# A change to a kernel

A Trainium2 kernel in raw Bass. Each change is traced through the code before it is run; then its result is given, and at the end why.

## The inputs

From the reference program:

~~~python
D_MODEL = 1024
BATCH = 1
SEQ = 256
DEPTH = 2
HEAD_DIM = 64
GDN_WIDTH = 3 * D_MODEL // 8
CONV_WIDTH = D_MODEL // 4
FOX_WIDTH = D_MODEL - GDN_WIDTH - CONV_WIDTH
MIX_WIDTH = GDN_WIDTH + CONV_WIDTH + FOX_WIDTH
GDN_HEADS = GDN_WIDTH // HEAD_DIM
FOX_HEADS = FOX_WIDTH // HEAD_DIM
GDN_SHORT_CONV = 4
GDN_CHUNK = 64
CONV_KERNEL = 31
FOX_BLOCK = 128
FFN_DENSE = ((8 * D_MODEL // 3 + 127) // 128) * 128
N_EXPERTS = 8
TOP_K = 2
FFN_EXPERT = 7 * D_MODEL // 2
MOE_BLOCK = 128
N_DENSE = (DEPTH + 1) // 2
N_MOE = DEPTH // 2
DEEPNORM_ALPHA = (2 * DEPTH) ** 0.25
DEEPNORM_BETA = (8 * DEPTH) ** -0.25
LN_EPS = 1e-5
NORM_EPS = 1e-6
IN_SIZES = (GDN_WIDTH, GDN_WIDTH, GDN_WIDTH, GDN_HEADS, GDN_HEADS, GDN_WIDTH,
            2 * CONV_WIDTH,
            FOX_WIDTH, FOX_WIDTH, FOX_WIDTH, FOX_HEADS)
IN_COLS = sum(IN_SIZES)
GRID_W = 64
CTX_LEN = 256
N_MIXERS = 4
Q_BLOCK = 128
ROPE_BASE = 10000.0
EPS = 1e-6
NEG_INF = -1e30
GQA_HEADS = 16
GQA_KV_HEADS = 4
def setup_inputs(seed=0):
    out = dict(first_inputs(seed))
    for name, value in second_inputs(seed + 1).items():
        if name != "x":
            out[name + "_2"] = value
    return out
def setup_inputs(seed=0):
    import zlib
    import numpy as np
    out = dict(_drawn_inputs(seed))
    spreads = {}
    factors = {'mix_scale': 3.266,
     'gdn_norm_w': 4.116,
     'cnv_dw_b': 5.077,
     'cnv_ln_g': 4.997,
     'cnv_ln_b': 8.0,
     'norm1_g_2': 8.0,
     'norm2_g_2': 6.481,
     'ffn_conv_b_2': 7.099,
     'gqa_q_norm_g_2': 8.0,
     'gqa_k_norm_g_2': 8.0,
     'mla_q_norm_g_2': 8.0,
     'mla_kv_norm_g_2': 8.0,
     'final_norm_g_2': 2.787}
    for name, (base, spread) in spreads.items():
        noise = np.random.default_rng([zlib.crc32(name.encode()), seed]).standard_normal(out[name].shape)
        drawn = base * np.exp(spread * noise) if base else spread * noise
        out[name] = jnp.asarray(drawn.astype(out[name].dtype))
    for name, factor in factors.items():
        out[name] = (out[name] * factor).astype(out[name].dtype)
    return out
~~~

## The kernel

This version passes the check below. Parts that the changes do not touch are left out, as marked.

~~~python
from contextlib import ExitStack
import numpy as np
import concourse.bass as bass
from concourse import mybir
P = 128
F32 = mybir.dt.float32
ALU = mybir.AluOpType
ACT = mybir.ActivationFunctionType
AX = mybir.AxisListType.X
D = 1024
T = 256
TT = T // P
KD = D // P
# ... lines 14 to 19 left out
NE = 8
# ... lines 21 to 26 left out
SLOT = 16
RING = 6
NBANK = 4
STAGES_A = [("in0", 25, 8), ("out0", 8, 8), ("up0", 2 * KF, 8), ("down0", 8, KF), ("in1", 25, 8), ("out1", 8, 8)]
BR = 32
NDYN = 15
# ... lines 33 to 35 left out
PK = 4
NPART = KE // PK
CK = 4
# ... lines 39 to 45 left out
def plan():
    size, source = {}, {}
    for array, group in (("a", STAGES_A), ("b", STAGES_B)):
        at = 0
        for name, n, k in group:
            size[name] = n, k
            source[name] = array, at
            at += -(-n * k // SLOT)
        source[array] = at
    tile, slot, src, free = {}, {}, [], []
    t = done = 0
    for name in ORDER:
        slot[name] = len(src)
        if name == "moe":
            continue
        if ":" in name:
            name, first, last = name.split(":")
            array, at = source[name]
            for g in range(int(first), int(last)):
                slot[name, g] = len(src)
                done += 1
                src += [(array, at + 3 * g + j) for j in range(3)]
                free += [("ada_done", done)] * 3
            continue
        n, k = size[name]
        array, at = source[name]
        slots = -(-n * k // SLOT)
        src += [(array, at + j) for j in range(slots)]
        tile[name] = t
        free += [("tile_done", t + min(n * k - 1, SLOT * j + SLOT - 1) // k + 1) for j in range(slots)]
        t += n
    return tile, slot, src, free, source["a"], source["b"]
TILE, SLOT0, SOURCE, FREE, N_A, N_B = plan()
def moe_phases():
    ups = [(part, i) for part in range(NPART) for i in range(PK)]
    out = []
    for n, ph in enumerate(ups):
        out.append(ph)
        if n >= PK and n % PK == 0 or n == len(ups) - 1:
            out += [((n - 1) // PK, PK + i) for i in range(PK)]
    return out
PHASES = moe_phases()
PH_CHUNKS = [KD // CK if i < PK else PK // CK for _, i in PHASES]
CHUNKS = [(ph, st) for ph, n in enumerate(PH_CHUNKS) for st in range(n)]
NCH = len(CHUNKS)
DOWN_AT = [sum(1 for _, i in PHASES[:ph] if i >= PK) for ph in range(len(PHASES))]
GATHERS = [(k, at, w) for k in range(KD) for at, w in ((0, 512), (512, 256))]
def ends_phase(c):
    return c >= 0 and CHUNKS[c][1] == PH_CHUNKS[CHUNKS[c][0]] - 1
def up_index(ph):
    part, i = PHASES[ph]
    return PK * part + i
def flips_first(c):
    part, i = PHASES[CHUNKS[c][0]]
    return i == PK and PHASES[CHUNKS[c][0] - 1] == (part, PK - 1)
def columns(parts):
    at, out = 0, {}
    for name, n in parts:
        out[name] = at
        at += n
    return out, at
PV_PARTS = []
for _l in range(2):
    PV_PARTS += [(f"conv{_l}", 36), (f"mix{_l}", 8), (f"dw{_l}", 62), (f"dwb{_l}", 2), (f"clg{_l}", 2), (f"clb{_l}", 2),
                 (f"gnorm{_l}", 1), (f"lmg{_l}", 8), (f"lmb{_l}", 8), (f"lfg{_l}", 8), (f"lfb{_l}", 8)]
for _l in range(2):
    PV_PARTS += [(f"adab{_l}", 48), (f"n1g{_l}", 8), (f"n2g{_l}", 8), (f"fcw{_l}", 3 * 44), (f"fcb{_l}", 44)]
PV_PARTS += [("gqg", 1), ("gkg", 1), ("mqg", 3), ("mkg", 2), ("fing", 8)]
PV, NPV = columns(PV_PARTS)
CST_PARTS = [("ident", P), ("ones", P), ("triT", P), ("triS", P), ("m0", P), ("half0", P), ("half1", P), ("blk", P),
             ("tri", P), ("neg", P)] + [(f"m{k}T", P) for k in range(6)] + [
             ("rot64", P), ("rot96", P), ("cos64", T), ("sin64", T), ("cos96", T), ("sin96", T)]
CST, NCST = columns(CST_PARTS)
FOX_PAIRS = [(h, t, t + 1) for h in range(0, H1, 2) for t in range(TT)]
GQA_PAIRS = [(h, t, 2 if t < 2 else 4) for h in range(0, QH, 2) for t in range(4)]
MLA_PAIRS = [(h, t, 4) for h in range(0, QH, 2) for t in range(TT)]
def build(nc, ws_a, ws_moe, ws_b, xT, ctxT, cT, pvec, prow, wsmall, wrouter, cst_d, out):
    with ExitStack() as ctx:
        sems = {}
        def sem(name):
            if name not in sems:
                sems[name] = ctx.enter_context(nc.semaphore(name))
            return sems[name]
        def sb(name, shape, dtype=F32):
            return ctx.enter_context(nc.sbuf_tensor(name, shape, dtype))
        ring = sb("ring", [P, RING * SLOT * P])
        X = sb("X_sb", [P, 2, KD, T])
        Y = sb("Y", [P, 2, KD, T])
        MIX = sb("MIX", [P, 2, KD, T])
        arena = sb("arena", [P, 22272])
        cst = sb("cst_sb", [P, NCST])
        pv = sb("pv", [P, NPV])
        pr = sb("pr", [P, 2, 24])
        wsm = sb("wsm", [P, 2, KD, 18])
        wrt = sb("wrt", [P, KD, NE])
        cvec = sb("cvec", [P, KD, 2])
# ... lines 142 to 146 left out
        def arena_at(at, n):
            return arena[:, at:at + n]
# ... lines 149 to 217 left out
        over = route[:, 64:120].rearrange("p (e k) -> p e k", e=NE)
        past = route[:, 120:240].rearrange("p (b e) -> p b e", b=NDYN)
# ... lines 220 to 248 left out
        mring = [ring[:, 0:8192], arena_at(0, 8192)]
        CB = [ap.rearrange("p (j c) -> p j c", j=NDYN)
              for ap in (ring[:, 8192:8192 + NDYN * 256], arena_at(8192, NDYN * 256), arena_at(12032, NDYN * 256))]
# ... lines 252 to 259 left out
        ws_up = ws_moe.rearrange("(e s) p (w c) -> s w p e c", e=NE, w=2)
        ws_dn = ws_moe.rearrange("(e s) p c -> s p e c", e=NE)
# ... lines 262 to 264 left out
                .rearrange("p (g f) -> p g f", g=2)
        def yrows(b):
            return (Yf[:, 2 * b * D:2 * (b + 1) * D] if b < 2 else Xf[:, 0:2 * D]).rearrange("p (g c) -> p g c", g=2)
        def acc(b):
            return (P0[:, 2 * b:2 * b + 2] if b < 2 else P1[:, 0:2])[:, :, 0:2 * P]
        SQH = arena_at(0, 4096).rearrange("p (k c) -> p k c", k=KD)
        ysum = rstd[:, T:2 * T]
        ln_eps, rms_eps = stat[:, 20:21], stat[:, 21:22]
        neg_gain = {name: small[:, 544 + 8 * j:552 + 8 * j] for j, name in enumerate(("lmg0", "lfg0", "lmg1", "lfg1"))}
        YN = Mf[:, 0:2048].rearrange("p (k t) -> p k t", k=KD)
        eid = sb("eid", [P, 16], mybir.dt.int32)
        class Count:
            def __init__(self, eng, own):
                self.eng, self.own, self.taken, self.made = eng, sem(own), {}, {}
            def take(self, name, n=1):
                self.taken[name] = self.taken.get(name, 0) + n
                self.eng.wait_ge(sem(name), self.taken[name])
            def link(self, ins, name=None):
                s = sem(name) if name else self.own
                self.made[s.name] = self.made.get(s.name, 0) + 1
                ins.then_inc(s, 1)
                self.eng.wait_ge(s, self.made[s.name])
        def tile_ready(eng, i):
            eng.wait_ge(sem("tile_done"), i + 1)
        def evac(i, b):
            return sem(f"evacuated{b}")
        def tile_out(ins, i):
            ins.then_inc(sem(f"evacuated{i % NBANK}"), 1)
        def wait_out(eng, i):
            eng.wait_ge(sem(f"evacuated{i % NBANK}"), i // NBANK + 1)
        def unit_over(eng, u):
            if u % CK == CK - 1 and ends_phase(u // CK):
                eng.wait_ge(sem("rows_done"), NB * (CHUNKS[u // CK][0] + 1))
            else:
                eng.wait_ge(sem("unit_done"), u + 1 - CHUNKS[u // CK][0])
        def chunk_over(eng, c):
            if ends_phase(c):
                eng.wait_ge(sem("rows_done"), NB * CHUNKS[c][0] + 1)
            else:
                eng.wait_ge(sem("fixed_done"), c + 1 - CHUNKS[c][0])
            eng.wait_ge(sem("copied_dve"), CK * (c + 1))
            eng.wait_ge(sem("copied_act"), CK * (c + 1))
        def banks_free(eng, ph, b):
            if PHASES[ph][1] < PK:
# ... lines 309 to 314 stand in the diff
            return P0[:, i % NBANK, 0:n]
        def bc(ap, shape):
            return ap.to_broadcast(shape)
        block = ctx.enter_context(nc.Block())
        @block.sync
        def _(sp):
            def slot_dma(pos, src):
                return sp.dma_start(ring[:, pos * SLOT * P:(pos + 1) * SLOT * P], src)
            def stream(n):
                if n >= RING:
                    name, count = FREE[n - RING]
                    sp.wait_ge(sem(name), count)
                array, i = SOURCE[n]
                slot_dma(n % RING, (ws_a if array == "a" else ws_b)[i]).then_inc(sem(f"weights{n % RING}"), 16)
            sp.dma_start(X[:, 1], xT).then_inc(sem("x_in"), 16)
            sp.dma_start(wsm[:, :, :, :], wsmall).then_inc(sem("small_in"), 16)
            sp.dma_start(pr[:, :, :], prow).then_inc(sem("rows_in"), 16)
            stream(0)
            sp.dma_start(cst[:, :], cst_d).then_inc(sem("consts_in"), 16)
            sp.dma_start(pv[:, :], pvec).then_inc(sem("params_in"), 16)
            stream(1)
            sp.dma_start(wrt[:, :, :], wrouter).then_inc(sem("router_in"), 16)
            sp.dma_start(cvec[:, :, :], cT).then_inc(sem("c_in"), 16)
            for n in range(2, SLOT0["moe"]):
                stream(n)
            sp.wait_ge(sem("tile_done"), TILE["out1"] + 8)
            sp.wait_ge(sem("ada_done"), 16)
            for c in range(NCH):
                ph, st = CHUNKS[c]
                part, i = PHASES[ph]
                if c == 1:
                    sp.wait_ge(sem("x_even"), 12)
# ... lines 347 to 360 stand in the diff
                    if n % RING < 4:
                        chunk_over(sp, NCH - 2)
                    else:
                        unit_over(sp, (CK * NCH - 1) // 3 * 3)
                    slot_dma(n % RING, ws_b[SOURCE[n][1]]).then_inc(sem(f"weights{n % RING}"), 16)
                    if i == RING - 1:
                        sp.wait_ge(sem("combined"), KD)
                        sp.dma_start(X[:, 0], ctxT).then_inc(sem("ctx_in"), 16)
                else:
                    stream(n)
            for t in range(TT):
                sp.wait_ge(sem("out_ready"), t + 1)
                sp.dma_start(out[t * P:(t + 1) * P, :], Yf[:, t * D:(t + 1) * D]).then_inc(sem("stored"), 16)
            sp.wait_ge(sem("stored"), 16 * TT)
        @block.tensor
        def _(pe):
            C = Count(pe, "pe_own")
            def weights(n):
                pe.wait_ge(sem(f"weights{n % RING}"), 16 * (n // RING + 1))
            def blockap(n, j):
                at = (n % RING) * SLOT * P + j * P
                return ring[:, at:at + P]
            def busy(to, n):
                for _ in range(n):
                    nc.tensor.matmul(to, c_("ones"), c_("cos64", T), start=True, stop=True)
            def linear_part(name, m, k, rhs, n, at, upto, ready=None):
                i = TILE[name] + m
                if at == 0 and i >= NBANK:
                    pe.wait_ge(sem(f"evacuated{i % NBANK}"), i // NBANK)
                for kk in range(at, upto):
                    b = m * k + kk
                    s = SLOT0[name] + b // SLOT
                    if b % SLOT == 0:
                        weights(s)
                    if ready:
                        ready(kk)
                    ins = nc.tensor.matmul(bank(i, n), blockap(s, b % SLOT), rhs(kk),
                                           start=kk == 0, stop=kk == k - 1)
                if upto == k:
                    ins.then_inc(sem("tile_done"), 1)
            def linear(name, tiles, k, rhs, n, first=0, ready=None):
                for m in range(first, first + tiles):
                    linear_part(name, m, k, rhs, n, 0, k, ready if m == first else None)
            def sums(name_in, k, rhs, n, out_ap, name_out, lhs=None):
                if name_in:
                    C.take(name_in)
                for kk in range(k):
                    ins = nc.tensor.matmul(out_ap, c_("ones") if lhs is None else lhs, rhs(kk),
                                           start=kk == 0, stop=kk == k - 1)
# ... lines 410 to 425 left out
            def ada(g, at, upto, b, half):
                s = SLOT0[f"ada{l}", g]
                if at == 0:
                    for j in range(3):
                        weights(s + j)
                for k in range(at, upto):
# ... lines 432 to 438 left out
            def ada_flip(to, n, n_adr):
                C.take("ada_rows")
                for q in range(2 * n):
                    ins = nc.tensor.transpose(to[:, 96 * q:96 * q + 96], ADR[n_adr][0:96, q * P:(q + 1) * P],
# ... lines 443 to 472 left out
            def attention(pairs, qk, vfn, pb, ptb, fill=0):
                n = len(pairs)
                def scores(p):
# ... lines 476 to 478 left out
                    for i in range(2):
                        q, kk = qk(h + i, t, nk)
                        nc.tensor.matmul(P1[:, (2 * p + i) % 4, 0:nk * P], q, kk, start=True, stop=True)\
# ... lines 482 to 513 left out
            for l in range(2):
# ... lines 515 to 529 left out
                def flip_fm(src, i):
                    for r in range(6):
                        ins = nc.tensor.transpose(P1[:, 2 * i + r // 3, r % 3 * P:(r % 3 + 1) * P],
                                                  src[:, 2 * r:2 * r + 2, :].rearrange("p g d -> p (g d)"), c_("ident"))
# ... lines 534 to 712 left out
                else:
# ... lines 714 to 729 left out
                    nc.tensor.matmul(P1[:, 1, 8:16], c_("tri"), picks[:, 1], start=True, stop=False)
                    nc.tensor.matmul(P1[:, 1, 8:16], c_("ones"), picks[:, 0], start=False, stop=True)
                    nc.tensor.matmul(P1[:, 1, 16:24], c_("ones"), picks[:, 0], start=True, stop=False)
                    nc.tensor.matmul(P1[:, 1, 16:24], c_("ones"), picks[:, 1], start=False, stop=True)\
                        .then_inc(sem("ranks"), 1)
                    ada_flip(P1[:, 3], 2, 2)
                    def gather(n):
                        k, at, w = GATHERS[n]
                        for t in range(TT):
                            ins = nc.tensor.matmul(gathered(n)[:, 0:w], XTM[:, t, k * P:(k + 1) * P], SEL[:, t, at:at + w],
                                                   start=t == 0, stop=t == TT - 1)
                        ins.then_inc(sem("gather"), 1)
                    busy(P1[:, 0, T:2 * T], 12)
                    C.take("x_rows", 2)
                    C.take("row_map")
                    C.take("ranks_read")
                    C.take("ramp_read")
                    for n in range(8):
                        if n == 7:
                            C.take("mod_ready", 2)
                        gather(n)
                    for n in range(8):
                        C.take(f"gathered{n % 2}")
                    def flip(n):
                        for j in range(2):
                            pe.wait_ge(sem("hidden"), NB * n + 2 + j)
                            if n:
                                pe.wait_ge(sem("hidden_stored"), 2 * n - 1 + j)
                            for g in range(3 * j, 3 * j + 3):
                                ins = nc.tensor.transpose(P1[:, 2 + j, g % 3 * P:(g % 3 + 1) * P], hidden_rows(g // 2)[:, g % 2],
                                                          c_("ident"))
                            ins.then_inc(sem("hidden_flipped"), 1)
                    for c in range(NCH):
                        if c == 1:
                            for n in range(8, len(GATHERS)):
                                if n >= 10:
                                    C.take(f"gathered{n % 2}")
                                gather(n)
                            C.take("gathered0")
                            C.take("gathered1")
                        ph, st = CHUNKS[c]
                        part, i = PHASES[ph]
                        last = ends_phase(c)
                        if flips_first(c):
                            flip(up_index(ph - 1))
# ... lines 775 to 794 stand in the diff
                        for kk in range(CK):
                            if kk == 1:
                                fixed(CK - 1).then_inc(sem("rows_done" if last else "fixed_done"), 1)
                            u = CK * c + kk
                            pe.wait_ge(sem("copied_dve"), u + 1)
                            pe.wait_ge(sem("copied_act"), u + 1)
# ... lines 801 to 807 stand in the diff
                                ins.then_inc(sem("unit_done"), 1)
                            if kk == 1 and ends_phase(c - 1) and PHASES[ph - 1][1] < PK and not flips_first(c):
                                flip(up_index(ph - 1))
                    pe.wait_ge(sem("gate_map"), 1)
                    flips = 2 * PK * NPART
                    for j in range(3):
                        pe.wait_ge(sem("hidden_stored"), flips + max(0, j - 1))
                        for d in range(2):
                            for t in range(TT):
                                g = 2 * j + d
                                ins = nc.tensor.transpose(P1[:, 2 + j % 2, (2 * d + t) * P:(2 * d + t + 1) * P],
                                                          SELG[:, t, g * P:(g + 1) * P], c_("ident"))
                        ins.then_inc(sem("hidden_flipped"), 1)
                    pe.wait_ge(sem("hidden_stored"), flips + 3)
                    for k in range(KD):
                        banks_free(pe, len(PHASES) - PK + k // 2, NB - 1)
                        if k == 2:
                            banks_free(pe, len(PHASES) - 1, NB - 1)
                        if k >= 2:
                            pe.wait_ge(sem("combined"), k - 1)
                        for g in range(NG):
                            ins = nc.tensor.matmul(P1[:, 2 + k % 2, 0:T], yrows(g // 2)[:, g % 2, k * P:(k + 1) * P],
                                                   SELT[:, g], start=g == 0, stop=g == NG - 1)
                        ins.then_inc(sem("combine"), 1)
                    mean_of(YN, lambda k: pe.wait_ge(sem("combined"), k + 1))
                    variance()
            busy(P1[:, 3, 0:T], 14)
            for k in range(KD):
                x_wait(k)
            for k in range(KD):
                square_of(k, 2 * T)
            for l in range(2):
                busy(P1[:, 1, 0:T], 10)
                C.take("rms_std")
                n = 2 * T
                def both(buf):
                    return lambda k: buf[:, :, k, :]
                if l == 0:
                    def head_norm(m):
                        C.take("head_sq")
                        nc.tensor.matmul(P1[:, m % 2, :], c_("blk"), SQ[:, m % 2, :], start=True, stop=True)\
                            .then_inc(sem("head_sum"), 1)
                    def head_rot(m):
                        C.take("head_normed")
                        src = Q2[:, 1, m] if m < 8 else K2[:, 1, m - 8]
                        if m >= 2:
                            C.take("head_turned")
                        nc.tensor.matmul(P1[:, 2 + m % 2, 0:T], c_("rot64"), src, start=True, stop=True)\
# ... lines 856 to 936 left out
        def _(act):
# ... lines 938 to 942 left out
            def attention(pairs, src, pb, ptb):
                n = len(pairs)
                for p in range(n + 2):
                    if p < n:
                        w = pairs[p][2] * P
                        for u in (2 * p, 2 * p + 1):
                            A.take("row_max")
                            a.activation(pb[:, u % 6, 0:w], src(u, w), ACT.Exp, bias=stat[:, u % 4:u % 4 + 1],
# ... lines 951 to 984 left out
            def squares(name, segs):
                for k in range(KD):
# ... lines 987 to 990 left out
                    src, dst = (X[:, :, k], SQH[:, k].rearrange("p (s t) -> p s t", s=2)) if segs == 2 else (x1[:, k], SQH[:, k, 0:T])
                    a.activation(dst, src, ACT.Square).then_inc(sem("sq"), 1)
# ... lines 993 to 1001 left out
            for l in range(2):
# ... lines 1003 to 1006 left out
                def side_in(m):
# ... lines 1008 to 1011 left out
                    elif m < 13:
                        tile_out(a.activation(cacc[:, m - 11, :], bank(i, T), ACT.Sigmoid), i)
                    elif m < 16:
# ... lines 1015 to 1128 left out
                        tile_out(a.activation(FS[:, m % 4, 0:T], bank(i, T), ACT.Silu), i)
                else:
                    A.take("top_diff")
                    a.activation(rt[:, 64:66], rt[:, 64:66], ACT.Exp).then_inc(sem("top_exp"), 1)
                    for t in range(TT):
                        A.take("x_flipped")
                        A.link(a.activation(XTM[:, t, :], P0[:, 2 * t:2 * t + 2, :].rearrange("p b c -> p (b c)"), ACT.Copy),
                               "x_rows")
                    def keep_rows(first):
                        for n in range(first, first + 8, 2):
                            k, at, w = GATHERS[n]
                            act.wait_ge(sem("gather"), n + 1)
                            A.link(a.activation(XG[:, k, at:at + w], gathered(n)[:, 0:w], ACT.Copy), "gathered0")
                    act.wait_ge(sem("experts_known"), 1)
                    mine = [act.value_load(eid[0:1, j:j + 1], min_val=0, max_val=1024 * (NE - 1)) for j in range(NDVE, NDYN)]
                    at = act.alloc_register()
                    keep_rows(0)
                    def store_flip(n):
                        for j in range(2):
                            act.wait_ge(sem("hidden_flipped"), 2 * n + j + 1)
                            a.activation(HT[:, n % 5, 3 * j * P:3 * (j + 1) * P], P1[:, 2 + j, 0:3 * P], ACT.Copy)\
                                .then_inc(sem("hidden_stored"), 1)
                    def silu(ph, b):
                        act.wait_ge(sem("rows_done"), NB * ph + b + 1)
                        a.activation(hidden_rows(b), acc(b)[:, :, 0:P], ACT.Silu).then_inc(sem("silu"), 1)
                    for c in range(NCH):
                        if c == 1:
                            keep_rows(8)
                        ph, st = CHUNKS[c]
                        ended = ends_phase(c - 1) and PHASES[ph - 1][1] < PK
                        if ended:
                            for b in range(NB if flips_first(c) else 1):
                                silu(ph - 1, b)
                        act.wait_ge(sem(f"moe_w{c % 2}"), 32 * (c // 2 + 1))
                        for kk in range(CK):
                            u = CK * c + kk
                            if kk == 1 and ended:
                                if flips_first(c):
                                    store_flip(up_index(ph - 1))
                                else:
                                    silu(ph - 1, 1)
                                    silu(ph - 1, 2)
                            if u >= 3:
                                unit_over(act, u - 3)
# ... lines 1173 to 1179 stand in the diff
                            store_flip(up_index(ph - 1))
                    for j in range(3):
                        act.wait_ge(sem("hidden_flipped"), 2 * PK * NPART + j + 1)
                        a.activation(SELT[:, 2 * j:2 * j + 2].rearrange("p g t -> p (g t)"), P1[:, 2 + j % 2, :], ACT.Copy)\
                            .then_inc(sem("hidden_stored"), 1)
                if l:
                    layer_norm(YN, "lfg1", "lfb1")
                else:
                    layer_norm(y1, "lfg0", "lfb0", (8, 4, (TILE["down0"] + KD - 2) % NBANK, 1, 0))
            act.wait_ge(sem("ctx_in"), 16)
            A.take("x_odd", 12)
            A.take("x_even", 12)
            squares(None, 2)
            for l in range(2):
                shifts(2, 0)
                if l == 0:
                    for m in range(14):
                        i = TILE["gin"] + m
                        tile_ready(act, i)
                        if m < 12:
                            if m >= 2:
                                A.take("head_normed")
                            tile_out(a.activation(RAW[:, m % 2, :], bank(i), ACT.Copy), i)
                            wait_out(act, i)
                            a.activation(SQ[:, m % 2, :], RAW[:, m % 2, :], ACT.Square).then_inc(sem("head_sq"), 1)
                        else:
                            A.take("head_normed")
                            tile_out(a.activation(VF2[:, m - 12, :], bank(i), ACT.Copy), i)
                        if 1 <= m <= 12:
                            root(rstd[:, :])
                    A.take("v_flipped")
                    A.link(a.activation(V2.rearrange("p t (m c) -> p m t c", m=2),
                                        P1f[:, 0:1024].rearrange("p (m t c) -> p m t c", m=2, t=4), ACT.Copy), "v_ready")
                    attention(GQA_PAIRS, lambda u, w: P1[:, u % 4, 0:w], PB, PTB)
                    squares("gout", 2)
                    shifts(2, 24)
                    for m in range(2 * KF):
                        i = TILE["fup0"] + m
                        tile_ready(act, i)
                        if m >= 4 and m % 2 == 0:
                            A.take("gated")
                        a.activation(FS[:, m % 4, :], bank(i), ACT.Identity, bias=v_("fcb0", m),
                                     scale=v_("fcw0", 3 * m + 1)).then_inc(sem("centre"), 1)
                        if m % 2:
# ... lines 1224 to 1278 left out
        def _(dve):
# ... lines 1280 to 1284 left out
            def inv_sqrt(dst, src, scale, eps):
                L(v.tensor_scalar(dst, src, scale, eps, ALU.mult, ALU.add))
# ... lines 1287 to 1342 left out
            for l in range(2):
# ... lines 1344 to 1352 left out
                if l == 0:
                    dve.wait_ge(sem("consts_in"), 16)
                    for c in (0, HD):
                        for at, name, n in ((0, "ident", 1), (1, "triT", 2), (3, "m0T", 6)):
                            L(v.tensor_copy(CM[c:c + HD, at:at + n],
# ... lines 1358 to 1391 left out
                def taps(first, last):
                    for j in range(first, last):
# ... lines 1394 to 1533 left out
                attention(FOX_PAIRS, prep, foxP,
                          lambda hp, t, src: v.tensor_scalar(mix1[:, 5 + hp, t * P:(t + 1) * P], src, v_(f"mix{l}", 5 + hp),
# ... lines 1536 to 1557 left out
                else:
# ... lines 1559 to 1564 left out
                    for e in range(NE):
                        L(v.memset(rank[:, :, e:e + 1], float(NE - e)))
# ... lines 1567 to 1572 left out
                    for j in range(2):
                        L(v.tensor_reduce(mx[j], lg, AX, ALU.max))
                        L(v.tensor_tensor(tmp, lg, bc(mx[j].unsqueeze(2), [P, TT, NE]), ALU.is_equal))
                        L(v.tensor_tensor(tmp, tmp, rank, ALU.mult))
                        L(v.tensor_reduce(rt[:, 52:54], tmp, AX, ALU.max))
                        L(v.tensor_tensor(oh[j], tmp, bc(rt[:, 52:54].unsqueeze(2), [P, TT, NE]), ALU.is_equal))
# ... lines 1579 to 1587 left out
                    e32 = IOTA[:, 0:256].rearrange("p (e c) -> p e c", c=BR)[:, :, 0]
# ... lines 1589 to 1591 left out
                    L(v.tensor_tensor(over, bc(cnt.unsqueeze(2), [P, NE, 7]), bc(e32[:, 1:8].unsqueeze(1), [P, NE, 7]),
                                      ALU.is_gt))
                    L(v.tensor_reduce(nblk, over, AX, ALU.add))
                    L(v.tensor_tensor_scan(pref, c_("ones", NE), nblk, 0.0, ALU.mult, ALU.add))
                    L(v.tensor_tensor(past, bc(pref.unsqueeze(1), [P, NDYN, NE]), bc(IOTA[:, 0:NDYN].unsqueeze(2), [P, NDYN, NE]),
                                      ALU.is_le))
                    L(v.tensor_reduce(owner, past, AX, ALU.add))
                    L(v.tensor_scalar(eid[:, 0:NDYN], owner, float(NE - 1), 1024.0, ALU.min, ALU.mult), "experts_known")
                    L(v.tensor_tensor(hi, pref, nblk, ALU.subtract))
                    L(v.tensor_scalar(hi, hi, float(BR), float(BR * (NE - 1)), ALU.mult, ALU.add))
                    L(v.tensor_tensor(hi, hi, e32, ALU.subtract))
                    L(v.scalar_tensor_tensor(slotm, rk, float(BR), bc(hi.unsqueeze(1), [P, TT, NE]), ALU.is_ge, ALU.mult))
                    L(v.tensor_tensor(slotm, slotm, rk, ALU.add))
                    L(v.tensor_tensor(slotm, slotm, bc(e32.unsqueeze(1), [P, TT, NE]), ALU.add))
# ... lines 1606 to 1608 left out
                    for t in range(TT):
                        L(v.tensor_scalar(SEL[:, t], IOTA, dest[:, 0, t:t + 1], None, ALU.is_equal))
                        L(v.scalar_tensor_tensor(SEL[:, t], IOTA, dest[:, 1, t:t + 1], SEL[:, t], ALU.is_equal, ALU.add),
                          "row_map" if t else None)
                    modulation(P1[:, 3], 1, 6, 2)
                    def keep_rows(first):
                        for n in range(first + 1, first + 8, 2):
                            k, at, w = GATHERS[n]
                            dve.wait_ge(sem("gather"), n + 1)
                            L(v.tensor_copy(XG[:, k, at:at + w], gathered(n)[:, 0:w]), "gathered1")
                    dve.wait_ge(sem("experts_known"), 1)
                    mine = [dve.value_load(eid[0:1, j:j + 1], min_val=0, max_val=1024 * (NE - 1)) for j in range(NDVE)]
                    at = dve.alloc_register()
                    keep_rows(0)
                    def take_rows(ph, b):
                        part, i = PHASES[ph]
                        if i < PK:
                            h = hidden_rows(b)
                            dve.wait_ge(sem("silu"), NB * up_index(ph) + b + 1)
                            v.tensor_tensor(h, h, acc(b)[:, :, P:2 * P], ALU.mult).then_inc(sem("hidden"), 1)
                        else:
                            dve.wait_ge(sem("rows_done"), NB * ph + b + 1)
                            y = yrows(b)[:, :, 2 * P * (i - PK):2 * P * (i - PK + 1)]
                            if part:
                                ins = v.tensor_tensor(y, y, acc(b), ALU.add)
                            else:
                                ins = v.tensor_copy(y, acc(b))
                            ins.then_inc(sem("summed"), 1)
                    for c in range(NCH):
                        if c == 1:
                            keep_rows(8)
                        ph, st = CHUNKS[c]
                        ended = ends_phase(c - 1)
                        if ended:
                            for b in range(NB if flips_first(c) else 1):
                                take_rows(ph - 1, b)
                        dve.wait_ge(sem(f"moe_w{c % 2}"), 32 * (c // 2 + 1))
                        for kk in range(CK):
                            u = CK * c + kk
                            if kk == 1 and ended and not flips_first(c):
                                take_rows(ph - 1, 1)
                                take_rows(ph - 1, 2)
                            if u >= 3:
                                unit_over(dve, u - 3)
# ... lines 1653 to 1659 stand in the diff
                            for j in range(NROW // P):
                                L(v.tensor_scalar(IOTA2[:, j * P:(j + 1) * P], ramp, float(P * j), None, ALU.add))
                            for t in range(TT):
                                L(v.tensor_scalar(SELG[:, t], IOTA2, dest[:, 0, t:t + 1], gate[:, 0, t:t + 1], ALU.is_equal,
                                                  ALU.mult))
                                L(v.tensor_scalar(SELT[:, 0:3].rearrange("p g t -> p (g t)"), IOTA2, dest[:, 1, t:t + 1],
                                                  gate[:, 1, t:t + 1], ALU.is_equal, ALU.mult))
                                L(v.tensor_tensor(SELG[:, t], SELG[:, t], SELT[:, 0:3].rearrange("p g t -> p (g t)"), ALU.add),
                                  "gate_map" if t else None)
                    for b in range(NB):
                        take_rows(len(PHASES) - 1, b)
                    for k in range(KD):
                        V.take("combine")
                        L(v.scalar_tensor_tensor(YN[:, k], x1[:, k], ALPHA, P1[:, 2 + k % 2, 0:T], ALU.mult, ALU.add), "combined")
                        part_of(YN, k)
                wide_norm(YN if l else y1, f"lfg{l}", f"lfb{l}")
            dve.wait_ge(sem("ctx_in"), 16)
            def both_rows(ap, k=KD):
                return ap
            def inverse(n):
                V.take("rms_std")
                L(v.reciprocal(rstd[:, 0:n], rstd[:, 0:n]))
            def scaled(segs, shift):
                if segs == 2:
                    for k in range(KD):
                        L(v.tensor_tensor(HN[:, :, k], X[:, :, k], rstd[:, :].rearrange("p (s t) -> p s t", s=2), ALU.mult),
                          "norm_scaled")
                        L(v.tensor_scalar(HN[:, 0, k], HN[:, 0, k], gs[:, k, 1:2], mod[:, l, shift + k, 1:2], ALU.mult, ALU.add),
                          "norm_dve")
                else:
                    for k in range(0, KD, 2):
                        L(v.tensor_tensor(HN[:, 1, k:k + 2], x1[:, k:k + 2], bc(rstd[:, 0:T].unsqueeze(1), [P, 2, T]), ALU.mult),
                          "norm_scaled")
                        L(v.tensor_scalar(HN[:, 1, k + 1], HN[:, 1, k + 1], gs[:, k + 1, 0:1], mod[:, l, shift + k + 1, 0:1],
                                          ALU.mult, ALU.add), "norm_dve")
            def gain(gname, scale):
                L(v.tensor_scalar(gs, mod[:, l, scale:scale + KD, :], 1.0, None, ALU.add))
                L(v.tensor_tensor(gs, gs, bc(v_(gname, 0, KD).unsqueeze(2), [P, KD, 2]), ALU.mult))
            def residual(name, segs, gate):
                n = len(segs) * T
                V.take("sq", 8 if name == "gout" else 2)
                for m in range(KD):
                    i = TILE[name] + m
                    tile_ready(dve, i)
# ... lines 1704 to 1715 left out
            for l in range(2):
# ... lines 1717 to 1719 left out
                if l == 0:
# ... lines 1721 to 1741 left out
                    attention(GQA_PAIRS, lambda u, h, t, w: P1[:, u % 4, 0:w], PB,
                              lambda hp, t, src: v.tensor_copy(MIX[:, t // 2, hp, t % 2 * P:(t % 2 + 1) * P], src))
# ... lines 1744 to 1748 left out
                else:
                    def lora(buf, k, n, g):
                        V.take("lora_std")
                        L(v.reciprocal(rstd[:, 0:n], rstd[:, 0:n]))
                        for kk in range(k):
                            L(v.scalar_tensor_tensor(buf[:, kk, :], buf[:, kk, :], v_(g, kk), rstd[:, 0:n],
                                                     ALU.mult, ALU.mult), "lora_normed" if kk == k - 1 else None)
# ... lines 1756 to 1772 left out
                    attention(MLA_PAIRS, lambda u, h, t, w: P1[:, u % 4, 0:w], PB,
                              lambda hp, t, src: v.tensor_copy(mix1[:, hp, t * P:(t + 1) * P], src))
# ... lines 1775 to 1802 left out
def tiles(w, starts, k, width=P):
    cols = []
    for st in starts:
        c = np.arange(st, st + P) if isinstance(st, int) else st
# ... lines 1807 to 1817 left out
def constants():
# ... lines 1819 to 1830 left out
    row, col = (t // 64).astype(np.float32), (t % 64).astype(np.float32)
    for dim, name, heads, at in ((64, "64", 2, 0), (32, "96", 1, 64)):
        half, q = dim // 2, dim // 4
        inv = (np.float32(10000.0) ** (-np.arange(0, half, 2, dtype=np.float32) / np.float32(half))).astype(np.float32)
        ar, ac = row[:, None] * inv, col[:, None] * inv
        ang = np.concatenate([ar, ar, ac, ac], axis=-1).T
        rot, cos, sin = np.zeros((P, P)), np.ones((P, T)), np.zeros((P, T))
        for h in range(heads):
            o = at + h * dim
# ... lines 1840 to 1849 left out
def kernel(**inputs):
# ... lines 1851 to 1863 left out
    w1 = z["moe_w1"][0].reshape(NE, KD, P, KE, P)
    w3 = z["moe_w3"][0].reshape(NE, KD, P, KE, P)
    up = np.stack([w1, w3], axis=1).transpose(0, 4, 3, 1, 2, 5).reshape(NE, KE, P, SLOT * P)
    down = z["moe_w2"][0].reshape(NE, KE, P, KD, P).transpose(0, 2, 3, 1, 4).reshape(NE, P, -1, SLOT * P)
# ... lines 1868 to 1882 left out
    assert ws_a.shape[0] == N_A and ws_b.shape[0] == N_B and ws_moe.shape[0] == NE * MOE_SLOTS
# ... lines 1884 to 1909 left out
    arrays = {
# ... lines 1911 to 1914 left out
        "wrouter": z["moe_router"][0].reshape(KD, P, NE).transpose(1, 0, 2), "cst": constants(),
# ... lines 1916 to 1923 left out
~~~

## The check

Each version is built for the chip and then run in the instruction-level simulator with its race detector on. The run must end, and the outputs must be finite and agree with the reference within bounds. A version can fail by a data race, a semaphore race, a deadlock, NaN or inf, wrong values, a read of memory that it has not written, or a refusal by the build. The simulator fills memory that was never written with NaN and refuses most reads of bytes that still belong to an earlier tile. The race detector takes semaphore waits and drains, with what follows from them, as order. Queue order serves between TensorE's matmuls and transposes, except in the row-tile case below; on another engine it does not order a compute instruction's write after an earlier compute instruction's read, whatever the distance. It also counts as data races, when nothing orders them, two engines on one PSUM bank and 32-partition quadrant, reads included; two matmuls from different row tiles of one tiling mode into one bank and quadrant; and two Pool instructions in which different Q7 cores both read or both write the same 16 partitions, the cores being counted from each operand's start partition. A wait on an engine's compute instruction covers its earlier compute instructions. Most reads of SBUF or PSUM bytes last written under another tensor's name are refused, padding included.

## Change 1, to the kernel above

~~~diff
--- before.py
+++ after.py
@@ -309,6 +309,10 @@
                 eng.wait_ge(sem("hidden"), NB * up_index(ph) + b + 1)
             else:
                 eng.wait_ge(sem("summed"), NB * DOWN_AT[ph] + b + 1)
+        def piece(row, ph, kk):
+            if PHASES[ph][1] < PK:
+                return row.rearrange("p (k h c) -> p k h c", h=2, k=CK)[:, kk]
+            return row.rearrange("p (h k c) -> p h k c", h=2, k=CK)[:, :, kk]
         def gathered(n):
             return P0[:, n] if n < NBANK else P1[:, n - NBANK if n < 2 * NBANK else 2 + n % 2]
         def bank(i, n=512):
@@ -347,14 +351,16 @@
                     sp.wait_ge(sem("x_odd"), 12)
                 if c >= 2:
                     chunk_over(sp, c - 2)
-                to = mring[c % 2].rearrange("p (e h c) -> p e h c", e=NE, h=2)
                 for h in range(2):
                     if i < PK:
-                        src = ws_up[up_index(ph), h, :, :, st * CK * P:(st + 1) * CK * P]
+                        e = h * NE // 2
+                        to = mring[c % 2].rearrange("p (e c) -> p e c", e=NE)[:, e:e + NE // 2]
+                        src = ws_up[up_index(ph), st, :, e:e + NE // 2, :]
                     else:
+                        to = mring[c % 2].rearrange("p (e h c) -> p e h c", e=NE, h=2)[:, :, h]
                         t = (2 * (i - PK) + h) * KE + PK * part
                         src = ws_dn[2 * KE * KD // SLOT + t // SLOT, :, :, t % SLOT * P:(t % SLOT + CK) * P]
-                    sp.dma_start(to[:, :, h], src).then_inc(sem(f"moe_w{c % 2}"), 16)
+                    sp.dma_start(to, src).then_inc(sem(f"moe_w{c % 2}"), 16)
             for n in range(SLOT0["moe"], len(SOURCE)):
                 i = n - SLOT0["moe"]
                 if i < RING:
@@ -775,20 +781,26 @@
                         pe.wait_ge(sem(f"moe_w{c % 2}"), 32 * (c // 2 + 1))
                         if i >= PK:
                             pe.wait_ge(sem("hidden_stored"), 2 * PK * (part + 1))
-                        def rows_by(g, kk, weights_of):
-                            k = CK * st + kk
+                        def rows_by(g, k, at, n, weights_of, whole):
                             x = XG[:, k] if i < PK else HT[:, (PK * part + k) % 5]
                             for j in range(4):
                                 b = 4 * g + j
-                                ins = nc.tensor.matmul(acc(g // 2)[BR * j:BR * (j + 1), g % 2], x[:, b * BR:(b + 1) * BR],
-                                                       weights_of(b), start=k == 0, stop=last and kk == CK - 1)
+                                ins = nc.tensor.matmul(acc(g // 2)[BR * j:BR * (j + 1), g % 2, at:at + n], x[:, b * BR:(b + 1) * BR],
+                                                       weights_of(b), start=k == 0, stop=k == whole - 1)
                             return ins
                         if st == 0 and ph:
                             banks_free(pe, ph - 1, 0)
+                        half_row = mring[c % 2].rearrange("p (e k c) -> p e k c", e=NE, k=KD)
                         w4 = mring[c % 2].rearrange("p (e h k c) -> p e h k c", e=NE, h=2, k=CK)
+                        def unit_rows(g, kk, up_weights, down_weights):
+                            if i >= PK:
+                                return rows_by(g, kk, 0, 2 * P, down_weights, CK)
+                            for k in (2 * kk, 2 * kk + 1):
+                                ins = rows_by(g, k, P * st, P, lambda b: up_weights(b, k), KD)
+                            return ins
                         def fixed(kk):
                             for g in range(2):
-                                ins = rows_by(g, kk, lambda b: w4[:, b, :, kk])
+                                ins = unit_rows(g, kk, lambda b, k: half_row[:, b, k], lambda b: w4[:, b, :, kk])
                             return ins
                         for kk in range(CK - 1):
                             fixed(kk)
@@ -801,7 +813,8 @@
                             for g in range(2, NG):
                                 if st == 0 and kk == 0 and g % 2 == 0 and ph:
                                     banks_free(pe, ph - 1, g // 2)
-                                ins = rows_by(g, kk, lambda b: CB[u % 3][:, min(b - NE, NDYN - 1)])
+                                ins = unit_rows(g, kk, lambda b, k: CB[u % 3][:, min(b - NE, NDYN - 1), k % 2 * P:(k % 2 + 1) * P],
+                                                lambda b: CB[u % 3][:, min(b - NE, NDYN - 1)])
                                 if last and kk == CK - 1 and g % 2:
                                     ins.then_inc(sem("rows_done"), 1)
                             if not (last and kk == CK - 1):
@@ -1173,7 +1186,7 @@
                             for j, e in enumerate(mine):
                                 act.reg_mov(at, act.to_reg(e))
                                 e = act.snap(at, min_val=0, max_val=1024 * (NE - 1))
-                                src = mring[c % 2][:, bass.ds(e, 1024)].rearrange("p (h k c) -> p h k c", h=2, k=CK)[:, :, kk]
+                                src = piece(mring[c % 2][:, bass.ds(e, 1024)], ph, kk)
                                 ins = a.activation(CB[u % 3][:, NDVE + j].rearrange("p (h c) -> p h c", h=2), src, ACT.Copy)
                             ins.then_inc(sem("copied_act"), 1)
                         if ended and not flips_first(c):
@@ -1653,7 +1666,7 @@
                             for j, e in enumerate(mine):
                                 dve.reg_mov(at, dve.to_reg(e))
                                 e = dve.snap(at, min_val=0, max_val=1024 * (NE - 1))
-                                src = mring[c % 2][:, bass.ds(e, 1024)].rearrange("p (h k c) -> p h k c", h=2, k=CK)[:, :, kk]
+                                src = piece(mring[c % 2][:, bass.ds(e, 1024)], ph, kk)
                                 ins = v.tensor_copy(CB[u % 3][:, j].rearrange("p (h c) -> p h c", h=2), src)
                             ins.then_inc(sem("copied_dve"), 1)
                         if c == NCH - 3:
~~~

### Trace

1. Hunks in order.
   - Helper `piece(row, ph, kk)`: up phases view a 1024-wide row as (k 4, h 2, c 128). Down phases keep (h, k, c).
   - Sync: an up chunk loads matrix `st` (w1 or w3) over all 8 k. The two DMAs split experts 0-3 and 4-7 of `mring[c % 2]`, each adding 16 to `moe_w{c % 2}`. Down loads are unchanged.
   - PE: `rows_by` takes k, a column start, a width and the group length. `unit_rows` runs two k per unit in up phases and writes columns `P*st` to `P*st+P`.
   - PE loop over g 2..5: `CB[u % 3]` is read in halves chosen by `k % 2`.
   - ACT and DVE: the copies into `CB` take their source from `piece`.

2. Does the DMA source match its destination? The host array `up` is transposed to (e, m, p, w, k, c), so a row is w*1024 + k*128 + c. `ws_up` is indexed (s, w, p, e, c) with c of 1024. `ws_up[up_index(ph), st, :, e:e + NE // 2, :]` is [128, 4, 1024], and `to` is also [128, 4, 1024]. `e = h * NE // 2` gives 0 and 4, so all 8192 columns are filled. Two DMAs add 32, which matches `32 * (c // 2 + 1)` on PE, ACT and DVE. `half_row` viewed as (e, k, c) with k=KD reads 8*8*128 = 8192 columns in the same order. The weights side agrees.

3. Do the dynamic copies agree with PE? For kk=0, `piece` yields columns 0..255 (k=0,1); for kk=3, columns 768..1023 (k=6,7). The destination `CB[...].rearrange("p (h c) -> p h c", h=2)` is [128, 2, 128], the same shape. PE reads `k % 2 * P` with k = 2kk and 2kk+1, hence halves 0 and 1. For g=2, b=8 gives row 0; for g=5, b=23 gives min(15, 14)=14. The register offset still spans `bass.ds(e, 1024)`. Both sides agree.

4. Can the second matrix's `start` damage the first? Each g has its own bank: `acc(g // 2)[..., g % 2]` gives P0 banks 0-3 and P1 banks 0-1. Each j has its own 32-partition quadrant. At st=0 the group on columns 0..127 runs k=0..7 and closes. At st=1, k=0 starts again and clears the written bits of bank and quadrant while overwriting columns 128..255. The Trainium skill's PSUM page says such a start clears bits, not data, over the zero region, so the finished w1 sums stay. No two groups are open in one bank and quadrant at once.

5. Do the signals still cover the work? `fixed(CK - 1)` returns the k=7 matmul of g=1. The last unit increments `rows_done` for g=3 and g=5 after k=7, and only at `last` (st=1), so SiLU reads columns 0..127 after both matrices finish. `banks_free` still stands before the first writes of st=0. For down phases, k=kk in 0..3 with `whole`=CK gives start at 0 and stop at 3. Its output is 256 wide, against [128, 2, 128] weights in `fixed`, as before. Counts per chunk and unit do not change.

6. Which `XG` data does chunk 0 need now? In the old code k = 4*st + kk, so c=0 read `XG[:, 0..3]` and c=1 read `XG[:, 4..7]`. In the new code c=0 (ph 0, i=0, st=0) reads these in `fixed` and in the units:
   - kk=0: `XG[:, 0]`, `XG[:, 1]`
   - kk=1: k=2,3
   - kk=2: k=4,5
   - kk=3: k=6,7

   Who has written `XG[:, 4..7]` by then?

7. `GATHERS` lists two entries per k, so n=0..7 covers k=0..3 and n=8..15 covers k=4..7. Before the chunk loop PE runs `for n in range(8)`. ACT and DVE run `keep_rows(0)`, touching n=0,2,4,6 and 1,3,5,7, so only k=0..3 is stored. The rest stands under `if c == 1: for n in range(8, len(GATHERS))` on PE, with `keep_rows(8)` under `if c == 1` on ACT and DVE. The diff moves none of these. PE therefore issues every c=0 matmul, k=4..7 included, before it issues gather 8. The gathered rows for k=4..7 cannot exist yet on any schedule.

8. Could this be a data race instead? `keep_rows(8)` waits for `gather` at 9 or 10 and above, values that come from PE instructions behind all of chunk 0. The late writes are ordered after the early reads. It is no deadlock either, since PE waits on nothing new. The reads simply meet older bytes.

9. What bytes are they? The lines defining `XG` are left out. Its size is 8*768 = 6144 columns. X, Y and MIX hold 4096 each. The ring has 12288 - 8192 - 3840 = 256 left. Arena has 22272 - 15872 = 6400 left above the third `CB` buffer, so a view in the top of `arena` fits. The arena serves the mixers and the dense FFN before this point. Old content under the same tensor name is finite and not refused. Any column there that was never written would be NaN and an unwritten read, which the printed lines do not settle.

10. What does the error do? Only up tile 0 (ph 0, w1 half) is wrong: half of its contraction uses old values, for every row block. At c=1 the w3 half runs after the late gathers and is correct. Hidden tile 0 of 28 is then silu(wrong) times the right w3 product, for all routed tokens. It flows through the down product, `YN`, the layer norm and the second part. One tile in 28 amounts to roughly a fifth of the expert output in norm, too large for rounding to hide.

11. Later up phases read a complete `XG`. One certain fault stands: chunk 0 consumes k=4..7 one chunk before they are gathered. The likeliest symptom is finite wrong values from earlier arena contents. The next likeliest is an unwritten read, if part of that range was never used.

Verdict before the run: it gives wrong values (chance of passing: 3 in 100).

### Result

The version produced NaN or inf.

~~~text
NonfiniteError: dt.float32@MIX_set:[[4096, 128], [1, 512]]_acted has 49152 nonfinite elements, 75%
~~~

## Trying a fix

Steps 6 and 7 found it: chunk 0 reads `XG[:, 4..7]` before gathers 8 to 15. The 49152 nonfinite elements are 75% of MIX's 128 by 512 activation output, likely downstream of the stale sums. All three engines must finish the late gathers before chunk 0.

~~~diff
--- before.py
+++ after.py
@@ -767,5 +767,5 @@
                             ins.then_inc(sem("hidden_flipped"), 1)
                     for c in range(NCH):
-                        if c == 1:
+                        if c == 0:
                             for n in range(8, len(GATHERS)):
                                 if n >= 10:
@@ -1166,5 +1166,5 @@
                         a.activation(hidden_rows(b), acc(b)[:, :, 0:P], ACT.Silu).then_inc(sem("silu"), 1)
                     for c in range(NCH):
-                        if c == 1:
+                        if c == 0:
                             keep_rows(8)
                         ph, st = CHUNKS[c]
@@ -1649,5 +1649,5 @@
                             ins.then_inc(sem("summed"), 1)
                     for c in range(NCH):
-                        if c == 1:
+                        if c == 0:
                             keep_rows(8)
                         ph, st = CHUNKS[c]
~~~

PE now takes the last `gathered0` and `gathered1` before any chunk 0 matmul, so all eight k are stored. The totals stay at 16 gathers and eight takes of each signal, and banks 2 and 3 of P1 are free by then. The engines move together, so no circular wait appears. The remaining risk is the left-out placement of `XG`, or another source of the nonfinite values; both look small. Chance of passing: 88 in 100.

The patched version passed the check.

The passing run confirms that moving the late gathers and both `keep_rows(8)` calls ahead of chunk 0 removes the failure; the patched version was not run on a chip. The three moved conditions were tested together. The patch cures the fault and keeps the whole change. It gives up the placing of gathers 8 to 15 behind chunk 0. The two runs differ only in these conditions, so the nonfinite values came from that order.

## Why change 1 failed

The rule is that operands be written before they are read, and here code order decides it. Before the change `k = CK * st + kk` kept chunk 0 within k=0..3, which the gathers ahead of the loop had filled. A chip would follow the same order and compute from whatever bytes stood there, so it would be harmed (not run). Which instruction wrote the reported result, and why that share of it, the printed lines do not settle.

The trace in hindsight. Steps 6 and 7 reached the cause. The forecast failed at steps 9 to 11. Step 9 placed `XG` in the top of `arena` because it would fit, which the code does not print, and then claimed "Old content under the same tensor name is finite and not refused", an assumption about bytes whose last writer was never traced. It admitted NaN in the next sentence, yet step 11 ranked finite values first.

Step 10 estimated "a fifth of the expert output" on the premise that the stale rows have ordinary size. It did not ask what a nonfinite row does. The setup states that unwritten memory is NaN. Neither the printed lines nor the runs prove the first bad value. The recounts of banks, signals, 6144 columns and 28 tiles hold.

To carry over. When a change reorders the contraction index of a loop whose operand is filled in instalments, list the indices each trip now reads against the instalments stored by then. Trace the last writer of the missing bytes before calling them finite.
